# A change to a kernel

A Trainium2 kernel in Tile. Each change is traced through the code before it is run; then its result is given, and at the end why.

## The inputs

From the reference program:

~~~python
D_MODEL = 1024
BATCH = 1
SEQ = 512
DEPTH = 1
A_HEADS = 4
A_HEAD_DIM = 128
IDX_HEADS = 8
IDX_DIM = 64
TOPK_MAX = 256
B_HEADS = 4
B_KEY_DIM = 128
B_VAL_DIM = 128
B_CHUNK = 64
C_HEADS = 4
C_Q_RANK = 384
C_KV_RANK = 256
C_NOPE = 128
C_ROPE = 64
C_V = 128
ROPE_THETA = 10000.0
REL_BUCKETS = 32
REL_MAX_DIST = 128
D_FF = -(-8 * D_MODEL // (3 * 256)) * 256
QBLOCK = 128
EPS = 1e-6
N_BRANCH = 3
NEG_BIG = -1e30
LB_FLOOR = 1e-30
A_WIDTH = A_HEADS * A_HEAD_DIM
B_WIDTH = B_HEADS * B_VAL_DIM
C_WIDTH = C_HEADS * C_V
IN_SPLITS = (A_HEADS * A_HEAD_DIM, A_HEAD_DIM, A_HEAD_DIM,
             IDX_HEADS * IDX_DIM, IDX_DIM, IDX_HEADS,
             B_HEADS * B_KEY_DIM, B_HEADS * B_KEY_DIM,
             B_HEADS * B_VAL_DIM, B_HEADS * B_VAL_DIM,
             C_Q_RANK, C_KV_RANK, C_ROPE,
             N_BRANCH * D_MODEL)
IN_COLS = sum(IN_SPLITS)
kernel_name = 'hybrid_dsa_hgrn2_mla_block'
_drawn_inputs = setup_inputs
def setup_inputs(seed: int = 0) -> dict:
    key = jax.random.key(seed)
    ks = jax.random.split(key, 24)
    f32 = jnp.float32
    res_scale = (2 * DEPTH) ** -0.5
    def dense(k, shape, fan_in, scale=1.0):
        return jax.random.normal(k, shape, f32) * (scale * fan_in ** -0.5)
    def gain(k, shape):
        return 1.0 + 0.02 * jax.random.normal(k, shape, f32)
    x = jax.random.normal(ks[0], (BATCH, SEQ, D_MODEL), f32)
    offset = jax.random.randint(ks[1], (BATCH, 1), 0, 4096, dtype=jnp.int32)
    positions = offset + jnp.arange(SEQ, dtype=jnp.int32)[None, :]
    return {
        'x': x,
        'positions': positions,
        'w_in': dense(ks[2], (DEPTH, D_MODEL, IN_COLS), D_MODEL),
        'w_up_a': dense(ks[3], (DEPTH, A_WIDTH, D_MODEL), A_WIDTH),
        'w_up_b': dense(ks[4], (DEPTH, B_WIDTH, D_MODEL), B_WIDTH),
        'w_up_c': dense(ks[5], (DEPTH, C_WIDTH, D_MODEL), C_WIDTH),
        'w_out': dense(ks[6], (DEPTH, D_MODEL, D_MODEL), D_MODEL, res_scale),
        'mla_q_norm': gain(ks[7], (DEPTH, C_Q_RANK)),
        'mla_w_qb': dense(ks[8], (DEPTH, C_Q_RANK, C_HEADS * (C_NOPE + C_ROPE)), C_Q_RANK),
        'mla_kv_norm': gain(ks[9], (DEPTH, C_KV_RANK)),
        'mla_w_kvb': dense(ks[10], (DEPTH, C_KV_RANK, C_HEADS * (C_NOPE + C_V)), C_KV_RANK),
        'hgrn_lb_logits': 0.5 * jax.random.normal(ks[11], (DEPTH, B_HEADS * B_KEY_DIM), f32),
        'hgrn_out_norm': gain(ks[12], (DEPTH, B_VAL_DIM)),
        'rel_bias': 0.5 * jax.random.normal(ks[13], (REL_BUCKETS, A_HEADS), f32),
        'attn_norm': gain(ks[14], (DEPTH, D_MODEL)),
        'ffn_norm': gain(ks[15], (DEPTH, D_MODEL)),
        'w_ffn_gate': dense(ks[16], (DEPTH, D_MODEL, D_FF), D_MODEL),
        'w_ffn_up': dense(ks[17], (DEPTH, D_MODEL, D_FF), D_MODEL),
        'w_ffn_down': dense(ks[18], (DEPTH, D_FF, D_MODEL), D_FF, res_scale),
        'final_norm': gain(ks[19], (D_MODEL,)),
    }
def setup_inputs(seed=0):
    import zlib
    import numpy as np
    out = dict(_drawn_inputs(seed))
    spreads = {}
    factors = {'mla_q_norm': 8.0,
     'mla_kv_norm': 8.0,
     'hgrn_out_norm': 8.0,
     'attn_norm': 4.17,
     'ffn_norm': 5.267,
     'final_norm': 8.049,
     'rel_bias': 2.987}
    for name, (base, spread) in spreads.items():
        noise = np.random.default_rng([zlib.crc32(name.encode()), seed]).standard_normal(out[name].shape)
        drawn = base * np.exp(spread * noise) if base else spread * noise
        out[name] = __import__('jax').numpy.asarray(drawn.astype(out[name].dtype))
    for name, factor in factors.items():
        out[name] = (out[name] * factor).astype(out[name].dtype)
    return out
~~~

## The kernel

This version passes the check below. Parts that the changes do not touch are left out, as marked.

~~~python
from contextlib import ExitStack
import numpy as np
import concourse.bass as bass
import concourse.tile as tile
from concourse import mybir
from concourse._compat import with_exitstack
F32 = mybir.dt.float32
F32R = mybir.dt.float32r
I32 = mybir.dt.int32
I8 = mybir.dt.int8
BF16 = mybir.dt.bfloat16
AF = mybir.ActivationFunctionType
ALU = mybir.AluOpType
PSUM = bass.MemoryType.PSUM
T = 512
NT = 4
D = 1024
NF = 22
NG = 37
WARM = 11
PLAIN = (0, 1, 2, 13)
SLACK = 500.0
EPS = 1e-6
NEG = -1e30
GONE = -3e38
INV_FREQ = ['0x1.0000000000000p+0', '0x1.7ff2220000000p-1', '0x1.1feb340000000p-1', '0x1.afd1360000000p-2',
# ... lines 27 to 30 left out
            '0x1.9e7c6e0000000p-9', '0x1.36d21a0000000p-9', '0x1.d22a500000000p-10', '0x1.5d931c0000000p-10',
            '0x1.0624de0000000p-10', '0x1.8929180000000p-11', '0x1.26d42c0000000p-11', '0x1.ba2e4c0000000p-12',
            '0x1.4b96be0000000p-12', '0x1.f150280000000p-13', '0x1.74eea60000000p-13', '0x1.17a8e40000000p-13']
TWO_PI = (6.28125, 0.0019378662109375, -2.559031372584286e-06)
INV_TWO_PI = 0.15915494309189535
ROUND = 12582912.0
LOG_STEP = 7.694373607635498
LOG_SCALE = 0.0625 * float(np.exp(-0.504 / LOG_STEP))
PI_F = 3.1415925
C_AQ, C_AK, C_AV, C_IQ, C_IK, C_BQ, C_BF, C_BI, C_BG, C_CQ, C_CKV, C_KPE, C_G = (
    0, 512, 640, 768, 1280, 1352, 1864, 2376, 2888, 3400, 3784, 4040, 4104)
def _consts():
    f = np.zeros((128, 512 + 32), np.float32)
    p = np.arange(128)
    f[:, 384:512] = np.where(p[None, :] <= p[:, None], 0.0, NEG)
    f[:, 512:544] = np.array([float.fromhex(v) for v in INV_FREQ], np.float32)[None, :]
    lv = np.zeros((128, 5, 16), np.int32)
    q = np.arange(32)
    for n in range(5):
        h = 1 << n
        s, t = p[:, None] % 32, q[q % (2 * h) >= h][None, :]
        lv[:, n] = (s // (2 * h) == t // (2 * h)) & (s % (2 * h) < h)
    return f, lv.reshape(128, 80)
class Buf:
    def __init__(self, plan, cls, shape, dt, name):
        self.cls, self.shape, self.dt = cls, tuple(shape), dt
        self.slot, self.real, self.left, self.free_at, self.log = None, None, 0, 0.0, []
        plan.count += 1
        self.name = f"{name}_{plan.count}"
class View:
    def __init__(self, buf, idx, steps=()):
        self.buf, self.idx, self.steps = buf, idx, steps
    @property
    def shape(self):
        return (128,) + self.idx.shape
    def __getitem__(self, key):
        key = key if isinstance(key, tuple) else (key,)
        return View(self.buf, self.idx[key[1:]], self.steps + (lambda a: a[key],))
    def rearrange(self, pattern, **sizes):
        left, right = (p.strip() for p in pattern.split("->"))
        def groups(side):
            out, depth = [], None
            for w in side.replace("(", " ( ").replace(")", " ) ").split()[1:]:
                if w == "(":
                    depth = []
                elif w == ")":
                    out.append(depth)
                    depth = None
                elif depth is not None:
                    depth.append(w)
                else:
                    out.append([w])
            return out
        known = dict(sizes)
        for grp, n in zip(groups(left), self.idx.shape):
            for w in grp:
                if w in known:
                    n //= known[w]
            for w in grp:
                known.setdefault(w, n)
        atoms = [w for grp in groups(left) for w in grp]
        order = [atoms.index(w) for grp in groups(right) for w in grp]
        idx = self.idx.reshape([known[w] for w in atoms]).transpose(order)
        idx = idx.reshape([int(np.prod([known[w] for w in grp])) for grp in groups(right)])
        return View(self.buf, idx, self.steps + (lambda a: a.rearrange(pattern, **sizes),))
    def part(self, a, b):
        return View(self.buf, self.idx, self.steps + (lambda v: v[a:b],))
    def bitcast(self, dt):
        return View(self.buf, self.idx, self.steps + (lambda a: a.bitcast(dt),))
    def to_broadcast(self, shape):
        return View(self.buf, np.broadcast_to(self.idx, shape[1:]), self.steps + (lambda a: a.to_broadcast(shape),))
    def real(self):
        b = self.buf
        if b.real is None:
            pool, tag = b.slot
            b.real = pool.tile([128, *b.shape], b.dt, tag=tag, name=b.name)
        a = b.real
        for s in self.steps:
            a = s(a)
        return a
class Op:
    __slots__ = ("choices", "prio", "deps", "users", "ready", "bufs", "start", "end", "engine", "late")
TABLES = (AF.Exp, AF.Ln, AF.Sigmoid, AF.Silu, AF.Sin)
class Plan:
    LIMIT = {"sw": 18, "sf": 5, "fs": 8, "mm": 4, "up": 2, "ot": 2, "s": 3, "t": 3, "wh": 2, "wl": 2, "whx": 1, "wlx": 1,
             "sm": 5, "pT": 5, "mux": 5, "dist": 1, "bucket": 1, "bits": 1, "ah": 5, "al": 5}
    def __init__(self, slots):
        self.slots, self.ops, self.shift, self.count, self.gate = slots, [], 0, 0, None
    def tile(self, cls, shape, dt=F32, name="", tag=None):
        b = Buf(self, cls, shape, dt, name)
        b.tag = tag or cls
        return View(b, np.arange(int(np.prod(shape))).reshape(shape))
    def engine(self, name):
        plan = self
        class E:
            def __getattr__(self, method):
                return lambda *a, **k: plan.add([(name, method, a, k)])
        return E()
    def add(self, choices):
        op = Op()
        op.choices, op.prio = choices, self.shift + len(self.ops)
        op.deps, op.users, op.ready, op.bufs, op.late = set(), [], 0.0, [], 0
        _, method, a, k = choices[0]
        args = list(a) + list(k.values())
        outs = [k[n] for n in ("out", "accum_out") if n in k]
        if "out" not in k:
            outs.append(a[0])
        for v in args:
            if not isinstance(v, View):
                continue
            write = any(v is o for o in outs)
            b = v.buf
            mask = 0
            for i in np.unique(v.idx // 64) if b.cls != "bank" else (0,):
                mask |= 1 << int(i)
            keep = []
            for other, m, w in b.log:
                if m & mask and (write or w) and other is not op:
                    op.deps.add(other)
                if not (write and m | mask == mask):
                    keep.append((other, m, w))
            keep.append((op, mask, write))
            b.log = keep
            if b not in op.bufs:
                op.bufs.append(b)
                b.left += 1
        if self.gate:
            op.deps.add(self.gate)
        for d in op.deps:
            d.users.append(op)
        op.late = len(op.deps)
        self.ops.append(op)
        return op
    @staticmethod
    def cost(engine, method, a, k):
# ... lines 166 to 171 left out
        if engine == "PE":
            rhs = a[2]
            n = rhs.idx.size
            if method == "transpose":
                return 109.0
            if rhs.buf.dt == F32R:
                return n / 2.4 + 3 if n >= 256 else n * 4 / 2.4
            return n * 4 / 2.4
        if engine == "ACT":
            return n / 1.2 + (52 if psum else 93) + 93 * sum(isinstance(k.get(x), View) for x in ("scale", "bias")) + (92 if "accum_out" in k else 0)
        if engine == "DVE":
            if method == "reciprocal":
                return n * 8 / 0.96 + 68
            one = method in ("tensor_copy", "tensor_scalar") and not psum
            return n / (1.92 if one else 0.96) + 68 + (60 if method == "scalar_tensor_tensor" else 0)
        if method == "tensor_tensor" and k.get("op") == ALU.pow:
            return 165.0 * n + 300
        if method == "tensor_scalar":
            return n * 2.5 + 176 if k["op0"] in (ALU.is_le, ALU.is_equal, ALU.is_ge) else n * 0.832 + 162
        return n * 2.105 + 147
    def run(self):
        LAT = {"PE": 190.0, "SP": 0.0}
        engines = ("PE", "DVE", "ACT", "Pool", "SP")
        clock = {e: 0.0 for e in engines}
        avail = {e: [] for e in engines}
        dma, table = 0.0, None
        for op in self.ops:
            if not op.late:
                for c in op.choices:
                    avail[c[0]].append(op)
        order = []
        free = {c: [(0.0, s) for s in v] for c, v in self.slots.items()}
        held = {}
        left = len(self.ops)
        queue = sorted((o for o in self.ops if o.choices[0][0] == "SP"), key=lambda o: o.prio)
        def room(op):
            t = 0.0
            for b in op.bufs:
                if b.slot is None:
                    if not free[b.cls] or held.get(b.tag, 0) >= self.LIMIT.get(b.tag, 99):
                        return None
                    t = max(t, min(f for f, _ in free[b.cls]))
            return t
        while left:
            best = None
            for e in engines:
                tf = clock[e]
                opts = []
                for op in avail[e] if e != "SP" else queue[0:1]:
                    if op.late:
                        continue
                    r = room(op)
                    if r is not None:
                        opts.append((max(tf, op.ready, r), op.prio, op))
                if not opts:
                    continue
                o = min(opts, key=lambda o: o[:2])
                if best is None or o[0] < best[0]:
                    best = (o[0], e, o[2])
# ... lines 231 to 241 left out
            if e == "ACT" and len(c[2]) > 2 and c[2][2] in TABLES and c[2][2] != table:
                table = c[2][2]
                dur += 1280.0
            if e == "SP":
                queue.pop(0)
                clock[e] = start + 460.0
                dma = max(dma, start + 1100.0) + dur
                end = dma + 910.0
            else:
# ... lines 251 to 253 left out
                avail[x[0]].remove(op)
            for b in op.bufs:
                if b.slot is None:
                    i = min(range(len(free[b.cls])), key=lambda i: free[b.cls][i][0])
                    b.slot = free[b.cls].pop(i)[1]
                    held[b.tag] = held.get(b.tag, 0) + 1
                b.left -= 1
                b.free_at = max(b.free_at, end + LAT.get(e, 130.0))
                if not b.left:
                    free[b.cls].append((b.free_at, b.slot))
                    held[b.tag] -= 1
            for u in op.users:
                same = any(x[0] == e for x in u.choices)
                u.ready = max(u.ready, end + (0.0 if same and e == "PE" else LAT.get(e, 130.0)) + (
                    SLACK if not same and u.choices[0][0] == "PE" else 0.0))
                u.late -= 1
                if not u.late:
                    for x in u.choices:
                        avail[x[0]].append(u)
            order.append((op, c))
            left -= 1
        return order
    def emit(self, nc):
        real = {"PE": nc.tensor, "DVE": nc.vector, "ACT": nc.scalar, "Pool": nc.gpsimd, "SP": nc.sync}
        fix = lambda v: v.real() if isinstance(v, View) else v
        for op, (e, method, a, k) in self.run():
            getattr(real[e], method)(*[fix(v) for v in a], **{n: fix(v) for n, v in k.items()})
@with_exitstack
def block_kernel(ctx: ExitStack, tc: tile.TileContext, x, positions, w_in, w_up_a, w_up_b, w_up_c, w_out, mla_q_norm,
                 mla_w_qb, mla_kv_norm, mla_w_kvb, hgrn_lb_logits, hgrn_out_norm, rel_bias, attn_norm, ffn_norm,
                 w_ffn_gate, w_ffn_up, w_ffn_down, final_norm, consts_f, consts_i, out):
    nc = tc.nc
    slots = {}
    for cls, n in (("st", 24), ("raw", 3), ("big", 10), ("hT", 2), ("g", NG), ("bank", 8)):
        pool = ctx.enter_context(tc.tile_pool(name="p_" + cls, bufs=1, **(dict(space=PSUM) if cls == "bank" else {})))
        slots[cls] = [(pool, f"{cls}{i}") for i in range(n)]
    cpool = ctx.enter_context(tc.tile_pool(name="cpool", bufs=1))
    plan = Plan(slots)
    V, A, P, PE, SP = (plan.engine(e) for e in ("DVE", "ACT", "Pool", "PE", "SP"))
    names = [0]
    def nm(s):
        names[0] += 1
        return f"{s}{names[0]}"
    def g(shape=(128, 512), dt=F32, name="g"):
        return plan.tile("g", shape[1:], dt, name)
    def o8(dt=F32R, name="o8"):
        return plan.tile("big", (4, 512), dt, name, tag="o8")
    def st(n=1, name="st"):
        return plan.tile("st", (n,), F32, name)
    def const(shape, dt=F32, name="c"):
        v = plan.tile(nm("const"), shape, dt, name)
        slots[v.buf.cls] = [(cpool, v.buf.cls)]
        v.buf.left = 1
        return v
    def bank(tag, shape=(128, 512)):
        return plan.tile("bank", shape[1:], F32, "ps", tag=tag)
    f32 = lambda ap: ap.bitcast(F32)
    def bcast(ap_1d, n):
        return bass.AP(tensor=ap_1d.tensor, offset=ap_1d.offset, ap=[[0, 128], [1, n]])
    xt = []
    def load_x(t):
        xa = g(name="xa")
        xb = g(name="xb")
        SP.dma_start(xa, x[0, t * 128:(t + 1) * 128, 0:512])
        SP.dma_start(xb, x[0, t * 128:(t + 1) * 128, 512:1024])
        xt.append((xa, xb))
    ident = const((128,), F32, "ident")
    P.memset(ident, 0.0)
    P.affine_select(out=ident, in_=ident, compare_op=ALU.not_equal, fill=1.0, base=0, pattern=[[-1, 128]],
                    channel_multiplier=1)
    warm = bank("t")
    for _ in range(WARM):
        PE.matmul(warm[:, 0:128], ident, ident, start=True, stop=True)
    mhalf = const((8,), F32, "mhalf")
    P.memset(mhalf, -0.5)
    load_x(0)
    gn = (g(name="gna"), g(name="gnb"))
    for i in range(2):
        SP.dma_start(gn[i], bcast(attn_norm[0, i * 512:(i + 1) * 512], 512))
    class W:
        pass
    def unit(segs, kt, width, tag=""):
        w = W()
        w.kt = kt
        w.hi = plan.tile("big", (kt, width), F32R, "whi", tag="wh" + tag)
        w.lo = plan.tile("big", (kt, width), F32R, "wlo", tag="wl" + tag)
        kk = max(1, min(kt, 1024 // width))
        while kt % kk:
            kk -= 1
        for k0 in range(0, kt, kk):
            n = min(kk, kt - k0)
            raw = plan.tile("raw", (n, width), F32, "raw")
            for src, c0 in segs:
                cols = src.shape[-1] if len(src.shape) == 2 else src.shape[-1] * src.shape[-2]
                s = src[k0 * 128:(k0 + n) * 128]
                if len(src.shape) == 2:
                    SP.dma_start(raw[:, :, c0:c0 + cols], s.rearrange("(k p) c -> p k c", p=128))
                else:
                    for k in range(n):
                        SP.dma_start(
                            raw[:, k, c0:c0 + cols].rearrange("p (a b) -> p a b", b=src.shape[-1]),
                            s[k * 128:(k + 1) * 128])
            A.copy(w.hi[:, k0:k0 + n], raw)
            V.tensor_sub(w.lo[:, k0:k0 + n], raw, f32(w.hi[:, k0:k0 + n]))
        return w
    def mm3(o, lh, ll, rh, rl, first, last):
        PE.matmul(o, lh, rh, start=first, stop=False)
        PE.matmul(o, lh, rl, start=False, stop=False)
        PE.matmul(o, ll, rh, start=False, stop=last)
    def colsA(o, w, c0, h, kt, tt=slice(0, 512)):
        for k in range(kt):
            mm3(o[:, tt], w.hi[:, k, c0:c0 + 128], w.lo[:, k, c0:c0 + 128], h[0][:, k, tt], h[1][:, k, tt], k == 0,
                k == kt - 1)
    def rowsB(o, h, t, w, c0, n, kt, k0=0, first=True, last=True):
        tt = slice(t * 128, (t + 1) * 128)
        for k in range(kt):
            mm3(o, h[0][:, k0 + k, tt], h[1][:, k0 + k, tt], w.hi[:, k, c0:c0 + n], w.lo[:, k, c0:c0 + n],
                first and k == 0, last and k == kt - 1)
    def rstd(m, n, name="r"):
        r = st(n, name)
        P.tensor_tensor(r, m, mhalf[:, 0:n], op=ALU.pow)
        return r
    def rms2(ss, name):
        m = st(1, "ms")
        V.scalar_tensor_tensor(m, ss[:, 0:1], EPS, ss[:, 1:2], op0=ALU.add, op1=ALU.add)
        return rstd(m, 1, name)
    def rms(ss, n, name):
        m = st(n, "ms")
        V.tensor_scalar(m, ss, EPS, None, op0=ALU.add)
        return rstd(m, n, name)
    def split_ps(hi_ap, lo_ap, pst):
        A.copy(hi_ap, pst)
        V.tensor_sub(lo_ap, pst, f32(hi_ap))
    hT = (plan.tile("hT", (8, 512), F32R, "hT_hi"), plan.tile("hT", (8, 512), F32R, "hT_lo"))
# ... lines 388 to 405 left out
    def src(c0, n):
        return wi[:, c0:c0 + n]
# ... lines 408 to 414 left out
    def rows_group(segs, width, put):
        pst = [bank("mm") for _ in range(NT)]
        nk = min(8, 2048 // width)
        while 8 % nk:
            nk -= 1
        for k0 in range(0, 8, nk):
            w = unit([(s[k0 * 128:(k0 + nk) * 128], c) for s, c in segs], nk, width)
            for t in range(NT):
                rowsB(pst[t][:, :width], hT, t, w, 0, width, nk, k0=k0, first=k0 == 0, last=k0 + nk == 8)
        for t in range(NT):
            put(t, pst[t])
    ikh = g(dt=F32R, name="ikh")
    ikl = (g(dt=F32R, name="ike"), g(dt=F32R, name="iko"))
    def two_parts(hi, los, pt, tt):
        A.copy(hi[:, tt], pt)
        for e, lo in enumerate(los):
            a, b = (0, 64) if e == 0 else (64, 128)
            V.tensor_sub(lo[:, tt].part(a, b), pt.part(a, b), f32(hi[:, tt]).part(a, b))
    def zeros(los):
        for e, lo in enumerate(los):
            for c in range(0, 512, 256):
                A.copy(lo[:, c:c + 256].part(*((64, 128), (0, 64))[e]), cm[:, 0:256].part(*((64, 128), (0, 64))[e]))
    def put1(t, p):
        A.copy(va[:, t], p[:, 0:128])
        ikz = g((128, 2, 64), name="ikz")
        for e in range(2):
            A.copy(ikz[:, e], p[:, 128:192])
        A.copy(iw[:, t], p[:, 192:200])
        A.copy(kpn[:, t], p[:, 200:264])
        pt = bank("t", (128, 128))
        PE.transpose(pt, ikz.rearrange("p a b -> p (a b)"), ident)
        two_parts(ikh, ikl, pt, slice(t * 128, (t + 1) * 128))
    def put4(t, p):
        cq[t] = g((128, 384), name="cq")
        A.copy(cq[t], p[:, 0:384])
    def put3(t, p):
        ckk[t] = g((128, 256), name="ckk")
        A.copy(ckk[t], p[:, 0:256])
    cqp = [bank("mm") for _ in range(NT)]
    wcq = []
    def cq_half(e):
        wcq.append(unit([(src(C_CQ, 384)[512 * e:512 * e + 512], 0)], 4, 384))
    def cq_mm(t, e):
        rowsB(cqp[t][:, :384], hT, t, wcq[e], 0, 384, 4, k0=4 * e, first=e == 0, last=e == 1)
# ... lines 459 to 481 left out
    SP.dma_start(invf, consts_f[:, 512:544])
    ci = const((5, 16), I8, "ci")
    cw = g((128, 5, 16), I32, "cw")
    SP.dma_start(cw.rearrange("p a b -> p (a b)"), consts_i)
    A.copy(ci, cw)
    id32 = const((1, 32), F32, "id32")
    for i in range(4):
        A.copy(id32[:, 0].part(32 * i, 32 * i + 32), ident[:, 32 * i:32 * i + 32].part(32 * i, 32 * i + 32))
    pos_i = const((4,), I32, "pos_i")
    SP.dma_start(pos_i, positions[0].rearrange("(a p) -> p a", p=128))
    posr_i = g(dt=I32, name="posr_i")
    SP.dma_start(posr_i, bass.AP(tensor=positions.tensor, offset=positions.offset, ap=[[0, 128], [1, 512]]))
    rb = const((32, 4), F32, "rb")
    SP.dma_start(rb.rearrange("p b h -> p (b h)"),
                 bass.AP(tensor=rel_bias.tensor, offset=rel_bias.offset, ap=[[0, 128], [1, 128]]))
    lbl = const((4,), F32, "lbl")
    SP.dma_start(lbl, hgrn_lb_logits[0].rearrange("(a p) -> p a", p=128))
    hgn = const((1,), F32, "hgn")
    SP.dma_start(hgn, hgrn_out_norm[0].rearrange("(p a) -> p a", a=1))
    qng = g((128, 384), name="qng")
    SP.dma_start(qng, bcast(mla_q_norm[0], 384))
    kvg = g((128, 256), name="kvg")
    SP.dma_start(kvg, bcast(mla_kv_norm[0], 256))
    zeros(ikl)
    rows_group([(src(C_AV, 128), 0), (src(C_IK, 72), 128), (src(C_KPE, 64), 200)], 264, put1)
    pos_f = const((4,), F32, "pos_f")
    V.tensor_copy(pos_f, pos_i)
    posr = g(name="posr")
    V.tensor_copy(posr, posr_i)
    sncs = g((128, 2, 4, 32), name="sncs")
    sn, cs = sncs[:, 0], sncs[:, 1]
    ang = g((128, 4, 32), name="ang")
    for t in range(NT):
        V.tensor_scalar(ang[:, t], invf, pos_f[:, t:t + 1], None, op0=ALU.mult)
    kk_ = g((128, 4, 32), name="kk")
    V.tensor_scalar(kk_, ang, INV_TWO_PI, ROUND, op0=ALU.mult, op1=ALU.add)
    V.tensor_scalar(kk_, kk_, ROUND, None, op0=ALU.subtract)
    for c in TWO_PI:
        V.scalar_tensor_tensor(ang, kk_, -c, ang, op0=ALU.mult, op1=ALU.add)
    V.tensor_scalar(ang, ang, PI_F, -PI_F, op0=ALU.min, op1=ALU.max)
    A.activation(sn, ang, AF.Sin)
    A.activation(cs, ang, AF.Sin, scale=0.5)
    V.tensor_mul(cs, cs, cs)
    V.tensor_scalar(cs, cs, -2.0, 1.0, op0=ALU.mult, op1=ALU.add)
    lbe = const((4,), F32, "lbe")
    V.tensor_sub(lbe, lbl, lbl)
    A.activation(lbe, lbe, AF.Exp)
    lbr = const((4,), F32, "lbr")
    V.reciprocal(lbr, lbe)
    V.tensor_mul(lbe, lbe, lbr)
    lb = const((4,), F32, "lb")
    V.tensor_sub(lb, lbe, lbe)
    lbm = const((4,), F32, "lbm")
    V.tensor_scalar(lbm, lb, 1e-30, None, op0=ALU.max)
    om = const((4,), F32, "om")
    V.tensor_scalar(om, lb, -1.0, 1.0, op0=ALU.mult, op1=ALU.add)
    rbd = const((16, 4), F32, "rbd")
    rb2 = rb.rearrange("p (k two) h -> p k two h", two=2)
    V.tensor_sub(rbd, rb2[:, :, 1], rb2[:, :, 0])
    cqT = (o8(name="cqT_hi"), o8(name="cqT_lo"))
    ckT = (o8(name="ckT_hi"), o8(name="ckT_lo"))
    kph = g(dt=F32R, name="kph")
    kpl = (g(dt=F32R, name="kpe"), g(dt=F32R, name="kpo"))
    zeros(kpl)
    def rope(dst, a, heads, t):
        c = cs[:, t:t + 1].to_broadcast([128, heads, 32]) if heads > 1 else cs[:, t:t + 1]
        s = sn[:, t:t + 1].to_broadcast([128, heads, 32]) if heads > 1 else sn[:, t:t + 1]
        tmp = g((128, heads, 64), name="rt")
        V.tensor_mul(dst[:, :, 0:32], a[:, :, 0:32], c)
        V.tensor_mul(tmp[:, :, 0:32], a[:, :, 32:64], s)
        V.tensor_mul(dst[:, :, 32:64], a[:, :, 32:64], c)
        V.tensor_mul(tmp[:, :, 32:64], a[:, :, 0:32], s)
        V.tensor_sub(dst[:, :, 0:32], dst[:, :, 0:32], tmp[:, :, 0:32])
        V.tensor_add(dst[:, :, 32:64], dst[:, :, 32:64], tmp[:, :, 32:64])
# ... lines 556 to 593 left out
    IDX_SCALE = float(np.float32((64 ** -0.5) * (8 ** -0.5)))
    for i in range(1, NT):
        S = 128 * (i + 1)
        sc = g(name="score")
        score[i] = sc
        for h in range(8):
            p = bank("s")
            q = iqT[h][:, i * 128:(i + 1) * 128]
            PE.matmul(p[:, :S], q, ikh[:, :S], start=True, stop=False)
            PE.matmul(p[:, :S], q, ikl[h % 2][:, :S], start=False, stop=True)
            rl = g(name="rl")
            A.activation(rl[:, :S], p[:, :S], AF.Relu)
            if h == 0:
                V.tensor_scalar(sc[:, :S], rl[:, :S], iw[:, i, 0:1], None, op0=ALU.mult)
            else:
                V.scalar_tensor_tensor(sc[:, :S], rl[:, :S], iw[:, i, h:h + 1], sc[:, :S], op0=ALU.mult, op1=ALU.add)
        V.scalar_tensor_tensor(sc[:, :S], sc[:, :S], IDX_SCALE, cm[:, 512 - S:512], op0=ALU.mult, op1=ALU.add)
    def topk_round(i):
        S = 128 * (i + 1)
        m8 = st(8, "m8")
        V.max(m8, score[i][:, :S])
        V.match_replace(score[i][:, :S], m8, score[i][:, :S], GONE)
    bias = {}
    def bias_unit(parts, heads):
        n = sum(128 * (i + 1) for i, _ in parts)
        d = plan.tile("g", (512,), F32, "dist", tag="dist")[:, :n]
        for i, c in parts:
            V.tensor_scalar(d[:, c:c + 128 * (i + 1)], posr[:, 0:128 * (i + 1)], -1.0, pos_f[:, i:i + 1], op0=ALU.mult,
                            op1=ALU.add)
        b = plan.tile("g", (512,), F32, "bucket", tag="bucket")[:, :n]
        V.tensor_scalar(b, d, 16.0, LOG_SCALE, op0=ALU.max, op1=ALU.mult)
        A.activation(b, b, AF.Ln)
        V.tensor_scalar(b, b, LOG_STEP, ROUND, op0=ALU.mult, op1=ALU.add)
        V.tensor_scalar(b, b, ROUND, 0.0, op0=ALU.subtract, op1=ALU.max)
        V.tensor_scalar(d, d, 0.0, 16.0, op0=ALU.max, op1=ALU.min)
        V.scalar_tensor_tensor(b, b, 15.0, d, op0=ALU.min, op1=ALU.add)
        bits = plan.tile("g", (4, 512), I8, "bits", tag="bits")
        for k in (4, 3, 2, 1):
            V.tensor_scalar(bits[:, k - 1, :n], b, float(1 << k), None, op0=ALU.is_ge)
            V.scalar_tensor_tensor(b, bits[:, k - 1, :n], -float(1 << k), b, op0=ALU.mult, op1=ALU.add)
        per = 512 // n
        for h0 in range(0, 4, per):
            stack = []
            for k in range(16):
                leaf = plan.tile("g", (per, n), F32, "mux", tag="mux" if k else "g")
                for e in range(per):
                    dk, tk = rbd[:, k, h0 + e:h0 + e + 1], rb[:, 2 * k, h0 + e:h0 + e + 1]
                    plan.add([("ACT", "activation", (leaf[:, e], b, AF.Identity), dict(scale=dk, bias=tk)),
                              ("DVE", "tensor_scalar", (leaf[:, e], b, dk, tk), dict(op0=ALU.mult, op1=ALU.add))])
                stack.append(leaf)
                lev = 0
                while k >> lev & 1:
                    top = stack.pop()
                    m = bits[:, lev:lev + 1, :n]
                    V.copy_predicated(stack[-1], m.to_broadcast([128, per, n]) if per > 1 else m, top)
                    lev += 1
            for e in range(per):
                for i, c in parts:
                    bias[h0 + e, i] = stack[0][:, e, c:c + 128 * (i + 1)]
    def block_mask(i):
        S = 128 * (i + 1)
        if i == 0:
            n = cm[:, 384:512]
        else:
            n = g(name="neg")[:, :S]
            V.tensor_scalar(n, score[i][:, :S], -2e38, NEG, op0=ALU.is_gt, op1=ALU.mult)
        for h in range(4):
            V.tensor_add(bias[h, i], bias[h, i], n)
    plan.shift += 1000000
    for i in range(1, NT):
        for _ in range(16):
            topk_round(i)
    plan.shift -= 1000000
    def background(fn, *a):
        plan.shift += 1000000
        plan.gate = plan.ops[-1]
        fn(*a)
        plan.gate = None
        plan.shift -= 1000000
    background(bias_unit, [(3, 0)], range(4))
    SC_C = float(np.float32(192 ** -0.5))
    wq = mla_w_qb[0].rearrange("k (h c) -> k h c", c=192)
    wk = mla_w_kvb[0].rearrange("k (h c) -> k h c", c=256)
    w = unit([(wq[:, :, 0:128], 0)], 3, 512)
    qnT = []
    for h in range(4):
        p = bank("mm")
        colsA(p, w, 128 * h, cqT, 3)
        q = g(name="qnT")
        A.activation(q, p, AF.Copy, scale=SC_C)
        qnT.append(q)
    w = unit([(wk[:, :, 0:128], 0)], 2, 512)
    knT = []
# ... lines 687 to 719 left out
    def soft(p, i, addend=None):
        S = 128 * (i + 1)
        s = plan.tile("g", (512,), F32, "sm", tag="sm")
# ... lines 723 to 738 left out
        pT = plan.tile("g", (512,), F32, "pT", tag="pT")
        A.copy(pT[:, :S], pt[:, :S])
        return pT
    def attend(h, logits, addend, value, dst):
        ot = bank("ot")
        for i in range(NT):
            S = 128 * (i + 1)
            p = bank("s")
            logits(p, i, S)
            pT = soft(p, i, addend(i, S))
            for j in range(i + 1):
                PE.matmul(ot[:, i * 128:(i + 1) * 128], value(j), pT[:, j * 128:(j + 1) * 128], start=j == 0,
                          stop=j == i)
        split_ps(dst[0][:, h], dst[1][:, h], ot)
    background(bias_unit, [(2, 0), (0, 384)], range(4))
    ocT = (o8(name="oc_hi"), o8(name="oc_lo"))
    def c_logits(h):
        def f(p, i, S):
            tt = slice(i * 128, (i + 1) * 128)
            n = max(S, 256)
            PE.matmul(p[:, :n], qpT[:, h, tt], kph[:, :n], start=True, stop=False)
            PE.matmul(p[:, :n], qpT[:, h, tt], kpl[h % 2][:, :n], start=False, stop=False)
            PE.matmul(p[:, :S], qnT[h][:, tt], knT[h][:, :S], start=False, stop=True)
        return f
    for h in range(4):
        attend(h, c_logits(h), lambda i, S: cm[:, 512 - S:512], lambda j, h=h: vc[j][:, h * 128:(h + 1) * 128], ocT)
    fT, kT, qT = {}, {}, {}
    def b_f(h, p):
        fT[h] = g(name="fT")
        kT[h] = g(name="kT")
        A.activation(fT[h], p, AF.Sigmoid)
        A.activation(kT[h], p, AF.Sigmoid, scale=-1.0)
        V.tensor_scalar(fT[h], fT[h], om[:, h:h + 1], lbm[:, h:h + 1], op0=ALU.mult, op1=ALU.add)
        V.tensor_scalar(kT[h], kT[h], om[:, h:h + 1], None, op0=ALU.mult)
    def b_q(h, p):
        qT[h] = g(name="qT")
        A.activation(qT[h], p, AF.Copy, scale=float(np.float32(128 ** -0.5)))
    def put2(t, p):
        bi[t] = g(name="bi")
        A.copy(bi[t], p)
    def put5(t, p):
        bgt[t] = g(name="bgt")
        A.activation(bgt[t], p, AF.Silu)
    background(bias_unit, [(1, 0)], range(4))
    rows_group([(src(C_BI, 512), 0)], 512, put2)
    rows_group([(src(C_BG, 512), 0)], 512, put5)
    obT = (o8(name="ob_hi"), o8(name="ob_lo"))
    def hgrn_pair(hs):
        qp, at, ac, tt_ = {}, {}, {}, {}
        for h in hs:
# ... lines 789 to 792 left out
            for c in range(4):
                for i in range(4):
                    m = 128 * c + 32 * i
                    PE.matmul(pd[:, c].part(32 * i, 32 * i + 32), kT[h][:, m:m + 32], qT[h][:, m:m + 32], start=True,
                              stop=True)
            V.tensor_mul(ac[h], pd, id32.to_broadcast([128, 4, 32]))
# ... lines 799 to 852 left out
        for h in hs:
# ... lines 854 to 883 left out
            pf = pt.rearrange("p a b -> p (a b)")
            A.activation(obT[0][:, h], pf, AF.Copy, scale=hgn)
            V.scalar_tensor_tensor(obT[1][:, h], pf, hgn, f32(obT[0][:, h]), op0=ALU.mult, op1=ALU.subtract)
    for pr in range(2):
        w = unit([(src(C_BF + 256 * pr, 256), 0)], 8, 256)
# ... lines 889 to 892 left out
        w = unit([(src(C_BQ + 256 * pr, 256), 0)], 8, 256)
        for c in range(2):
            p = bank("mm")
            colsA(p, w, 128 * c, hT, 8)
            b_q(2 * pr + c, p)
        hgrn_pair((2 * pr, 2 * pr + 1))
    aqT = []
    for u in range(2):
        w = unit([(src(C_AQ + 256 * u, 256), 0)], 8, 256)
        for c in range(2):
            p = bank("mm")
            colsA(p, w, 128 * c, hT, 8)
            q = g(name="aqT")
            A.activation(q, p, AF.Copy, scale=float(np.float32(128 ** -0.5)))
            aqT.append(q)
    w = unit([(src(C_AK, 128), 0)], 8, 128)
    p = bank("mm")
# ... lines 910 to 912 left out
    mixed = [None] * 8
    def branch(n, wu, o, first):
        wuu = None
        for u in range(4):
# ... lines 917 to 938 left out
    def a_logits(h):
        def f(p, i, S):
            PE.matmul(p[:, :S], aqT[h][:, i * 128:(i + 1) * 128], akT[:, :S], start=True, stop=True)
        return f
    for h in range(4):
        attend(h, a_logits(h), lambda i, S, h=h: bias[h, i], lambda j: va[:, j], oaT)
# ... lines 945 to 951 left out
    def acc8(hi_of, lo_of, wsrc, nk, tail):
        us = nk // 2
        held = []
        for u in range(us):
            w = unit([(wsrc[u * 256:(u + 1) * 256], 0)], 2, 1024)
            if u >= us - tail:
                held.append((u, w))
                continue
            for t in range(NT):
                for half in range(2):
                    yield_mm(t, half, [(u, w)], u == 0, False, hi_of, lo_of)
        return held
    def yield_mm(t, half, lst, first, last, hi_of, lo_of):
        tt = slice(t * 128, (t + 1) * 128)
        cc = slice(half * 512, (half + 1) * 512)
        for n, (u, w) in enumerate(lst):
            for k in range(2):
                kk = 2 * u + k
                mm3(banks[half][t], hi_of(kk)[:, tt], lo_of(kk)[:, tt], w.hi[:, k, cc], w.lo[:, k, cc],
                    first and n == 0 and k == 0, last and n == len(lst) - 1 and k == 1)
    mh = lambda k: mx[k // 4][0][:, k % 4]
    ml = lambda k: mx[k // 4][1][:, k % 4]
    held = acc8(mh, ml, w_out[0], 8, 2)
# ... lines 975 to 977 left out
    h2 = (plan.tile("hT", (8, 512), F32R, "h2_hi"), plan.tile("hT", (8, 512), F32R, "h2_lo"))
    hf = [plan.tile("big", (8, 256), F32, "hf", tag="o8") for _ in range(2)]
# ... lines 980 to 990 left out
    ff = {}
    def ffn_mm(f, parts):
        if f not in ff:
            w = unit([(w_ffn_gate[0][:, f * 128:(f + 1) * 128], 0), (w_ffn_up[0][:, f * 128:(f + 1) * 128], 128)], 8, 256,
                     "x" if f < 2 else "")
            ff[f] = (w, bank("mm"), bank("mm"))
        w, p1, p2 = ff[f]
        for tt in parts:
            colsA(p1, w, 0, h2, 8, tt)
            colsA(p2, w, 128, h2, 8, tt)
# ... lines 1001 to 1003 left out
    def sums():
        y = [[hf[t][:, 4 * k:4 * k + 4] for t in range(2)] for k in range(2)]
        t12 = plan.tile("big", (2, 4, 256), F32, "t12", tag="o8")
        t34 = plan.tile("big", (2, 4, 256), F32, "t34", tag="o8")
# ... lines 1008 to 1012 left out
        for n, tf in enumerate((t12, t34)):
            hi = plan.tile("big", (2, 4, 256), F32R, "th", tag="o8")
            lo = plan.tile("big", (2, 4, 256), F32R, "tl", tag="o8")
# ... lines 1016 to 1020 left out
    def block(k, t):
        return h2[0][:, k, t], h2[1][:, k, t]
    def ffn_seven(wsrc, f, tsum):
        t1, t2, t3, t4 = tsum
        x = []
        for e in range(2):
            raw = plan.tile("raw", (4, 256), F32, "raw")
            SP.dma_start(raw, wsrc[0][512 * e:512 * e + 512, f * 128:f * 128 + 256].rearrange("(k p) c -> p k c", p=128))
            x.append([raw[:, :, 0:128], raw[:, :, 128:256]])
        def two(v):
            hi = plan.tile("g", (4, 128), F32R, "sh", tag="sw")
            lo = plan.tile("g", (4, 128), F32R, "sl", tag="sw")
            A.copy(hi, v)
            V.tensor_sub(lo, v, f32(hi))
            return hi, lo
        def add(method, a, b):
            o = plan.tile("g", (4, 128), F32, "sf", tag="sf")
            getattr(V, method)(o, a, b)
            return o
        def prod(o, wt, h):
            for k in range(4):
                mm3(o, wt[0][:, k], wt[1][:, k], h[0][:, k], h[1][:, k], k == 0, k == 3)
# ... lines 1043 to 1084 left out
        parts = (a[:, 0:256], a[:, 256:512], b[:, 0:256], b[:, 256:512])
# ... lines 1086 to 1097 left out
    def a_part(k, e):
        if k not in ahl:
            hi = plan.tile("g", (512,), F32R, "ah", tag="ah")
            lo = plan.tile("g", (512,), F32R, "al", tag="al")
            A.copy(hi, act[k])
            V.tensor_sub(lo, act[k], f32(hi))
            ahl[k] = (hi, lo)
        return ahl[k][e]
    banks = [[bank("mm") for _ in range(NT)], [bank("s"), bank("s"), bank("t"), bank("t")]]
    ah = lambda k: a_part(k, 0)
    al = lambda k: a_part(k, 1)
    held = acc8(ah, al, w_ffn_down[0], NF, 2)
# ... lines 1110 to 1136 left out
_INS = ['x', 'positions', 'w_in', 'w_up_a', 'w_up_b', 'w_up_c', 'w_out', 'mla_q_norm', 'mla_w_qb', 'mla_kv_norm',
        'mla_w_kvb', 'hgrn_lb_logits', 'hgrn_out_norm', 'rel_bias', 'attn_norm', 'ffn_norm', 'w_ffn_gate', 'w_ffn_up',
        'w_ffn_down', 'final_norm']
def kernel(**inputs):
# ... lines 1141 to 1143 left out
    arrays, args = {}, []
    given = [(n, np.ascontiguousarray(inputs[n])) for n in _INS] + list(zip(("consts_f", "consts_i"), _consts()))
    for name, a in given:
        arrays[f"in_{name}"] = a
        args.append(nc.dram_tensor(f"in_{name}", a.shape, mybir.dt.from_np(a.dtype), kind="ExternalInput").ap())
    args.append(nc.dram_tensor("out_0", (1, T, D), F32, kind="ExternalOutput").ap())
# ... lines 1150 to 1154 left out
~~~

## The check

Each version is built for the chip and then run in the instruction-level simulator with its race detector on. The run must end, and the outputs must be finite and agree with the reference within bounds. A version can fail by a data race, a semaphore race, a deadlock, NaN or inf, wrong values, a read of memory that it has not written, or a refusal by the build. The simulator fills memory that was never written with NaN and refuses most reads of bytes that still belong to an earlier tile. Tile gives a tile its slot at its first write; tiles of one tag take their slots in the order in which the code first writes them, while other ready work may be reordered; a deadlock over slots is found when the kernel is built. The race detector takes semaphore waits and drains, with what follows from them, as order. Queue order serves between TensorE's matmuls and transposes, except in the row-tile case below; on another engine it does not order a compute instruction's write after an earlier compute instruction's read, whatever the distance. It also counts as data races, when nothing orders them, two engines on one PSUM bank and 32-partition quadrant, reads included; two matmuls from different row tiles of one tiling mode into one bank and quadrant; and two Pool instructions in which different Q7 cores both read or both write the same 16 partitions, the cores being counted from each operand's start partition. A wait on an engine's compute instruction covers its earlier compute instructions. Most reads of SBUF or PSUM bytes last written under another tensor's name are refused, padding included.

## Change 1, to the kernel above

~~~diff
--- before.py
+++ after.py
@@ -34,16 +34,19 @@
 TWO_PI = (6.28125, 0.0019378662109375, -2.559031372584286e-06)
 INV_TWO_PI = 0.15915494309189535
 ROUND = 12582912.0
-LOG_STEP = 7.694373607635498
-LOG_SCALE = 0.0625 * float(np.exp(-0.504 / LOG_STEP))
+BOUNDS = tuple(range(1, 17)) + tuple(int(np.ceil(16 * 8 ** (k / 16))) for k in range(1, 16))
+TL = 640
 PI_F = 3.1415925
 C_AQ, C_AK, C_AV, C_IQ, C_IK, C_BQ, C_BF, C_BI, C_BG, C_CQ, C_CKV, C_KPE, C_G = (
     0, 512, 640, 768, 1280, 1352, 1864, 2376, 2888, 3400, 3784, 4040, 4104)
 def _consts():
-    f = np.zeros((128, 512 + 32), np.float32)
+    f = np.zeros((128, 512 + 32 + TL), np.float32)
     p = np.arange(128)
     f[:, 384:512] = np.where(p[None, :] <= p[:, None], 0.0, NEG)
     f[:, 512:544] = np.array([float.fromhex(v) for v in INV_FREQ], np.float32)[None, :]
+    d = 511 - np.arange(TL)
+    f[:32, 544:] = p[:32, None] == np.sum(d[None, :] >= np.array(BOUNDS)[:, None], 0)[None, :]
+    f[32, 544:1056] = np.arange(512)
     lv = np.zeros((128, 5, 16), np.int32)
     q = np.arange(32)
     for n in range(5):
@@ -113,7 +116,7 @@
 TABLES = (AF.Exp, AF.Ln, AF.Sigmoid, AF.Silu, AF.Sin)
 class Plan:
     LIMIT = {"sw": 18, "sf": 5, "fs": 8, "mm": 4, "up": 2, "ot": 2, "s": 3, "t": 3, "wh": 2, "wl": 2, "whx": 1, "wlx": 1,
-             "sm": 5, "pT": 5, "mux": 5, "dist": 1, "bucket": 1, "bits": 1, "ah": 5, "al": 5}
+             "sm": 5, "pT": 5, "ah": 5, "al": 5}
     def __init__(self, slots):
         self.slots, self.ops, self.shift, self.count, self.gate = slots, [], 0, 0, None
     def tile(self, cls, shape, dt=F32, name="", tag=None):
@@ -132,8 +135,9 @@
         op.deps, op.users, op.ready, op.bufs, op.late = set(), [], 0.0, [], 0
         _, method, a, k = choices[0]
         args = list(a) + list(k.values())
-        outs = [k[n] for n in ("out", "accum_out") if n in k]
-        if "out" not in k:
+        outs = [k[n] for n in ("out", "accum_out") if n in k] + k.get("outs", [])
+        args += k.get("outs", [])
+        if "out" not in k and "outs" not in k:
             outs.append(a[0])
         for v in args:
             if not isinstance(v, View):
@@ -184,6 +188,8 @@
                 return n * 8 / 0.96 + 68
             one = method in ("tensor_copy", "tensor_scalar") and not psum
             return n / (1.92 if one else 0.96) + 68 + (60 if method == "scalar_tensor_tensor" else 0)
+        if method == "branch":
+            return 1500.0
         if method == "tensor_tensor" and k.get("op") == ALU.pow:
             return 165.0 * n + 300
         if method == "tensor_scalar":
@@ -277,6 +283,9 @@
         real = {"PE": nc.tensor, "DVE": nc.vector, "ACT": nc.scalar, "Pool": nc.gpsimd, "SP": nc.sync}
         fix = lambda v: v.real() if isinstance(v, View) else v
         for op, (e, method, a, k) in self.run():
+            if method == "branch":
+                k["body"](nc, *[fix(v) for v in a], *[fix(v) for v in k["outs"]])
+                continue
             getattr(real[e], method)(*[fix(v) for v in a], **{n: fix(v) for n, v in k.items()})
 @with_exitstack
 def block_kernel(ctx: ExitStack, tc: tile.TileContext, x, positions, w_in, w_up_a, w_up_b, w_up_c, w_out, mla_q_norm,
@@ -324,6 +333,12 @@
     warm = bank("t")
     for _ in range(WARM):
         PE.matmul(warm[:, 0:128], ident, ident, start=True, stop=True)
+    dpool = ctx.enter_context(tc.tile_pool(name="dpool", bufs=1, space=bass.MemoryType.DRAM))
+    def dram(n, name):
+        v = plan.tile(nm("dram"), (n,), F32, name)
+        slots[v.buf.cls] = [(dpool, v.buf.cls)]
+        v.buf.left = 1
+        return v
     mhalf = const((8,), F32, "mhalf")
     P.memset(mhalf, -0.5)
     load_x(0)
@@ -494,6 +509,22 @@
     rb = const((32, 4), F32, "rb")
     SP.dma_start(rb.rearrange("p b h -> p (b h)"),
                  bass.AP(tensor=rel_bias.tensor, offset=rel_bias.offset, ap=[[0, 128], [1, 128]]))
+    rbk = const((4,), F32, "rbk")
+    SP.dma_start(rbk.part(0, 32), rel_bias)
+    oh = (g(name="oh"), g((128, 128), name="oh"))
+    tb = (g(name="tb"), g((128, 128), name="tb"))
+    table, skew = dram(TL, "table"), dram(4 * TL, "skew")
+    for n, (a, b) in enumerate(((0, 512), (512, TL))):
+        SP.dma_start(oh[n].part(0, 32), consts_f[0:32, 544 + a:544 + b])
+        p = bank("t")[:, 0:b - a].part(0, 4)
+        PE.matmul(p, rbk.part(0, 32), oh[n].part(0, 32), start=True, stop=True)
+        A.copy(tb[n].part(0, 4), p)
+        SP.dma_start(table[:, a:b].part(0, 4), tb[n].part(0, 4))
+    SP.dma_start(skew, View(table.buf, table.idx, (
+        lambda a: bass.AP(tensor=a.tensor, offset=a.offset, ap=[[0, 128], [1, 4 * TL]]),)))
+    line = g(name="line")
+    SP.dma_start(line, bass.AP(tensor=consts_f.tensor, offset=consts_f.offset + 32 * consts_f.shape[1] + 544,
+                               ap=[[0, 128], [1, 512]]))
     lbl = const((4,), F32, "lbl")
     SP.dma_start(lbl, hgrn_lb_logits[0].rearrange("(a p) -> p a", p=128))
     hgn = const((1,), F32, "hgn")
@@ -508,6 +539,12 @@
     V.tensor_copy(pos_f, pos_i)
     posr = g(name="posr")
     V.tensor_copy(posr, posr_i)
+    ext = [const((1,), F32, "ext") for _ in range(2)]
+    odd = const((1,), I32, "odd")
+    jkp = g(name="jkp")
+    for e, u, v in ((ext[0], posr, line), (ext[1], line, posr)):
+        V.tensor_tensor_reduce(out=jkp, in0=u, in1=v, scale=1.0, scalar=-3e38, op0=ALU.subtract, op1=ALU.max, accum_out=e)
+    V.scalar_tensor_tensor(odd, ext[0], -1.0, ext[1], op0=ALU.mult, op1=ALU.not_equal)
     sncs = g((128, 2, 4, 32), name="sncs")
     sn, cs = sncs[:, 0], sncs[:, 1]
     ang = g((128, 4, 32), name="ang")
@@ -535,9 +572,6 @@
     V.tensor_scalar(lbm, lb, 1e-30, None, op0=ALU.max)
     om = const((4,), F32, "om")
     V.tensor_scalar(om, lb, -1.0, 1.0, op0=ALU.mult, op1=ALU.add)
-    rbd = const((16, 4), F32, "rbd")
-    rb2 = rb.rearrange("p (k two) h -> p k two h", two=2)
-    V.tensor_sub(rbd, rb2[:, :, 1], rb2[:, :, 0])
     cqT = (o8(name="cqT_hi"), o8(name="cqT_lo"))
     ckT = (o8(name="ckT_hi"), o8(name="ckT_lo"))
     kph = g(dt=F32R, name="kph")
@@ -614,42 +648,45 @@
         V.max(m8, score[i][:, :S])
         V.match_replace(score[i][:, :S], m8, score[i][:, :S], GONE)
     bias = {}
-    def bias_unit(parts, heads):
-        n = sum(128 * (i + 1) for i, _ in parts)
-        d = plan.tile("g", (512,), F32, "dist", tag="dist")[:, :n]
-        for i, c in parts:
-            V.tensor_scalar(d[:, c:c + 128 * (i + 1)], posr[:, 0:128 * (i + 1)], -1.0, pos_f[:, i:i + 1], op0=ALU.mult,
-                            op1=ALU.add)
-        b = plan.tile("g", (512,), F32, "bucket", tag="bucket")[:, :n]
-        V.tensor_scalar(b, d, 16.0, LOG_SCALE, op0=ALU.max, op1=ALU.mult)
-        A.activation(b, b, AF.Ln)
-        V.tensor_scalar(b, b, LOG_STEP, ROUND, op0=ALU.mult, op1=ALU.add)
-        V.tensor_scalar(b, b, ROUND, 0.0, op0=ALU.subtract, op1=ALU.max)
-        V.tensor_scalar(d, d, 0.0, 16.0, op0=ALU.max, op1=ALU.min)
-        V.scalar_tensor_tensor(b, b, 15.0, d, op0=ALU.min, op1=ALU.add)
-        bits = plan.tile("g", (4, 512), I8, "bits", tag="bits")
-        for k in (4, 3, 2, 1):
-            V.tensor_scalar(bits[:, k - 1, :n], b, float(1 << k), None, op0=ALU.is_ge)
-            V.scalar_tensor_tensor(b, bits[:, k - 1, :n], -float(1 << k), b, op0=ALU.mult, op1=ALU.add)
-        per = 512 // n
-        for h0 in range(0, 4, per):
-            stack = []
-            for k in range(16):
-                leaf = plan.tile("g", (per, n), F32, "mux", tag="mux" if k else "g")
-                for e in range(per):
-                    dk, tk = rbd[:, k, h0 + e:h0 + e + 1], rb[:, 2 * k, h0 + e:h0 + e + 1]
-                    plan.add([("ACT", "activation", (leaf[:, e], b, AF.Identity), dict(scale=dk, bias=tk)),
-                              ("DVE", "tensor_scalar", (leaf[:, e], b, dk, tk), dict(op0=ALU.mult, op1=ALU.add))])
-                stack.append(leaf)
-                lev = 0
-                while k >> lev & 1:
-                    top = stack.pop()
-                    m = bits[:, lev:lev + 1, :n]
-                    V.copy_predicated(stack[-1], m.to_broadcast([128, per, n]) if per > 1 else m, top)
-                    lev += 1
-            for e in range(per):
-                for i, c in parts:
-                    bias[h0 + e, i] = stack[0][:, e, c:c + 128 * (i + 1)]
+    def load_bias():
+        b3 = [g(name="bias3") for _ in range(4)]
+        b20 = [g(name="bias2") for _ in range(4)]
+        b1 = [g((128, 2, 256), name="bias1") for _ in range(2)]
+        for h in range(4):
+            bias[h, 3], bias[h, 2], bias[h, 0] = b3[h], b20[h][:, 0:384], b20[h][:, 384:512]
+            bias[h, 1] = b1[h // 2][:, h % 2]
+        keys = [(h, i) for i in (3, 2, 1, 0) for h in range(4)]
+        for h, i in keys:
+            S = 128 * (i + 1)
+            first = TL * h + 511 - 128 * i
+            SP.dma_start(bias[h, i], View(skew.buf, np.arange(S), (
+                lambda a, first=first, S=S: bass.AP(tensor=a.tensor, offset=a.offset + first,
+                                                    ap=[[4 * TL - 1, 128], [1, S]]),)))
+        scr = [g(name="scr") for _ in range(4)]
+        def general(nc, odd, posr, pos_f, rb, *tiles):
+            q = nc.gpsimd
+            for v in tiles[:4]:
+                q.memset(v[:, 0:1], 0.0)
+            r = q.value_load(odd[0:1, 0:1])
+            with tc.If(r != 0):
+                for i in range(NT):
+                    S = 128 * (i + 1)
+                    d, w, e, u = (v[:, :S] for v in tiles[:4])
+                    q.tensor_scalar(d, posr[:, :S], -1.0, pos_f[:, i:i + 1], op0=ALU.mult, op1=ALU.add)
+                    bh = [t for t, k in zip(tiles[4:], keys) if k[1] == i]
+                    for h in range(4):
+                        q.tensor_scalar(bh[h], d, 1.0, rb[:, 0, h:h + 1], op0=ALU.is_lt, op1=ALU.mult)
+                    q.tensor_scalar(w, d, float(BOUNDS[0]), None, op0=ALU.is_ge)
+                    for k in range(1, 32):
+                        if k < 31:
+                            q.tensor_scalar(e, d, float(BOUNDS[k]), None, op0=ALU.is_ge)
+                            q.tensor_tensor(w, w, e, op=ALU.subtract)
+                        for h in range(4):
+                            q.tensor_scalar(u, w, rb[:, k, h:h + 1], None, op0=ALU.mult)
+                            q.tensor_tensor(bh[h], bh[h], u, op=ALU.add)
+                        w, e = e, w
+        plan.add([("Pool", "branch", (odd, posr, pos_f, rb), dict(
+            body=general, outs=scr + [bias[k] for k in keys]))])
     def block_mask(i):
         S = 128 * (i + 1)
         if i == 0:
@@ -670,7 +707,6 @@
         fn(*a)
         plan.gate = None
         plan.shift -= 1000000
-    background(bias_unit, [(3, 0)], range(4))
     SC_C = float(np.float32(192 ** -0.5))
     wq = mla_w_qb[0].rearrange("k (h c) -> k h c", c=192)
     wk = mla_w_kvb[0].rearrange("k (h c) -> k h c", c=256)
@@ -750,7 +786,6 @@
                 PE.matmul(ot[:, i * 128:(i + 1) * 128], value(j), pT[:, j * 128:(j + 1) * 128], start=j == 0,
                           stop=j == i)
         split_ps(dst[0][:, h], dst[1][:, h], ot)
-    background(bias_unit, [(2, 0), (0, 384)], range(4))
     ocT = (o8(name="oc_hi"), o8(name="oc_lo"))
     def c_logits(h):
         def f(p, i, S):
@@ -779,7 +814,6 @@
     def put5(t, p):
         bgt[t] = g(name="bgt")
         A.activation(bgt[t], p, AF.Silu)
-    background(bias_unit, [(1, 0)], range(4))
     rows_group([(src(C_BI, 512), 0)], 512, put2)
     rows_group([(src(C_BG, 512), 0)], 512, put5)
     obT = (o8(name="ob_hi"), o8(name="ob_lo"))
@@ -896,6 +930,7 @@
             colsA(p, w, 128 * c, hT, 8)
             b_q(2 * pr + c, p)
         hgrn_pair((2 * pr, 2 * pr + 1))
+    load_bias()
     aqT = []
     for u in range(2):
         w = unit([(src(C_AQ + 256 * u, 256), 0)], 8, 256)
~~~

### Trace

1. Hunks in order.
- Constants: `LOG_STEP`, `LOG_SCALE` go; `BOUNDS` (31 values) and `TL = 640` come.
- `_consts`: `f` widens to 1184 columns; rows 0..31 of 544:1184 hold a one-hot, row 32 of 544:1056 holds 0..511.
- `LIMIT`: tags `mux`, `dist`, `bucket`, `bits` go.
- `add`, `cost`, `emit`: an op named `branch` with an `outs` list, emitted through `body`.
- `dpool`: a DRAM pool, helper `dram`.
- `rbk`, `oh`, `tb`, `table`, `skew`, `line`: two matmuls into `bank("t")`, copies, DMAs through DRAM.
- `ext`, `odd`, `jkp`: two `tensor_tensor_reduce` and one `scalar_tensor_tensor` on DVE.
- `rbd` goes.
- `bias_unit` becomes `load_bias`: 10 bias tiles, 16 DMAs, 4 `scr` tiles, Pool `value_load` and `tc.If`.
- Three `background(bias_unit, ...)` calls go; `load_bias()` follows the last `hgrn_pair`.

2. Does the table reproduce the old buckets? 16·8^(k/16) for k = 1..15 is 18.2, 20.7, 23.6, 26.9, 30.6, 34.9, 39.7, 45.3, 51.5, 58.7, 66.8, 76.1, 86.7, 98.7, 112.4; none is near an integer. The ceilings are 19, 21, 24, 27, 31, 35, 40, 46, 52, 59, 67, 77, 87, 99, 113. The bucket is the count of bounds ≤ d: d = 0 gives 0, d = 16 gives 16, d = 19 gives 17, d = 511 gives 31, d < 0 gives 0. The old code gave min(d,16) + min(floor(7.694·ln(d/16)), 15); at d = 19, 7.694·0.172 = 1.32 gives 17, at d = 113, 15.04 gives 31. The two agree.

3. The matmuls. `rbk.part(0, 32)` is [32, 4] = `rel_bias`; `oh[0].part(0, 32)` is [32, 512], `oh[1]` [32, 128]. The output is [4, 512] and [4, 128], `start=True, stop=True`, at most 2 KiB per partition, one bank each. Both operands and the output start at partition 0, which fits the tile-position rule in the Trainium skill, "TensorE: Matmul & The Clock Gate". Each `bank("t")` is a new tile with ACT as sole reader. `A.copy(tb[n].part(0, 4), p)` and the DMA out touch only rows 0..3, all written. Entry [h, c] is `rel_bias[bucket(511 − c), h]`.

4. `skew`. `table` is [128, 640] in DRAM; rows 0..3 get columns 0:512 and 512:640. The source pattern `[[0, 128], [1, 4 * TL]]` reads flat 0..2559, exactly rows 0..3. A repeated source is allowed by the Trainium skill, "DMA: Bandwidth & Descriptors"; the destination names each element once. The same page warns that one queue does not order two DMAs. Here the hand-built pattern keeps `tensor=a.tensor` and `a.offset` of the pool tile, and `View(table.buf, table.idx, ...)` puts the read after both writes in the plan. Whether Tile attaches the wait to such a pattern is not in the printed lines; this stays the open risk.

5. The skewed loads. The address for partition p, column j is `first` + 2559p + j = 2560p + 640h + (511 − 128i − p + j). The table column c gives d = 511 − c = 128i + p − j, query minus key.
- (h, i) = (0, 3): `first` = 127, S = 512; c runs from 0 (p = 127, j = 0) to 638 (p = 0, j = 511).
- (2, 1): `first` = 1663, S = 256; c from 256 to 638.
- (3, 0): `first` = 2431; the last address is 2431 + 2559·127 + 127 = 327551, below 128·2560 = 327680.

No c leaves 0..639, so no head or row is crossed. The odd step is on the DRAM side; the SBUF side is a plain slice. `b20[h]` is covered by 0:384 and 384:512, `b1` by its two halves, so `block_mask` reads only loaded bytes.

6. `odd`. `line` starts at flat 32·1184 + 544, row 32, values 0..511. `posr` is offset + j. `ext[0]` = max(posr − line) = offset, `ext[1]` = −offset, exact below 2^24. Then (`ext[0]`·−1) ≠ `ext[1]` is 0 on all partitions. All inputs start at partition 0. `jkp` is written twice on DVE under one tile name, a dependency that Tile records. The write is int32 from a compare, 4 bytes to SBUF. The Trainium skill does not say whether `tensor_tensor_reduce` takes `subtract` with `max`.

7. The branch. `r = 0`, so the body of `tc.If(r != 0)` does not run, and the loaded bias stands. `value_load` reads `odd[0:1, 0:1]`, written in step 6. The four `q.memset(v[:, 0:1], 0.0)` stand before the `If`, so each `scr` tile gets its slot by a first write outside the block. All Pool operands are in SBUF from partition 0, so core k keeps partitions 16k..16k+15 in every operand. Among the neighbours on Pool are the `rstd` calls on `st` tiles, other bytes. The body holds 4·(1+4+1+60+248) = 1256 instructions, each a `tensor_scalar` or `tensor_tensor` of kinds that `cost` lists for Pool. Were it run, `w` at k is [bucket = k] after the subtraction and `w, e = e, w` carries the next threshold; k = 31 uses `BOUNDS[30]`. That is right as well.

8. Ordering around the block. `outs` includes all 16 bias views, so `add` marks them written: the branch follows the 16 DMAs and `block_mask` follows the branch. `choices[0]` has `a[0] = odd`, and the new `"outs" not in k` keeps it a read. The head of `cost` is left out; the `branch` return comes after it.

9. Can slots deadlock? Each slot is its own tag with `bufs=1`, and `emit` writes in a simulated order in which a slot is freed before reuse. The block is scheduled as one unit and needs `posr`, 10 bias tiles and 4 `scr` tiles, 15 of 37 `g` slots. Every earlier holder of those slots ends before it in that order, so no cycle forms. The SP queue takes `queue[0:1]` by priority: the bias DMAs need 10 free slots after `hgrn_pair`, while 3 `score` tiles and `posr` are held, and they wait on no later SP op. Before, the same 10 bias tiles were held through HGRN; now they are not, which lowers the peak. `dram` sets `left = 1`, so those slots are never freed.

10. Removed work. `rbd` had only `bias_unit` as reader. `background` keeps `plan.gate`, now unused in the printed lines. The bias waits move from `copy_predicated` to the DMAs and the block. The `Ln` use goes. SBUF growth is `rbk`, two `ext` and `odd`, less `rbd` (256 bytes), and is small.

11. Weighing. Indices, bounds and values close in steps 2 to 6, first writes in steps 3, 5 and 7. No printed line gives a certain fault. The riskiest new access is the read of `table` and `skew` through hand-built patterns; it should be closed by `tensor=a.tensor` on the pool tile, with the two `table[:, a:b].part(0, 4)` writes covering all it reads. Next come a refusal of `tensor_tensor_reduce` or `value_load`, and semaphore handling across the skipped `If`. The version is expected to pass.

Verdict before the run: it passes the check (chance of passing: 60 in 100).

### Result

The version deadlocked.

~~~text
DeadlockException: Deadlock detected!
Tile scr_689_2465 (needed by I-2469, InstMemset from kernel.py::669) is waiting for a slot of tag 'g1' of pool 'p_g' (bufs=1); all of that tag's slots are held by posr_130_325.
Tile ac_559_3769 (needed by I-3770, InstTensorTensor from kernel.py::289) is waiting for a slot of tag 'g21' of pool 'p_g' (bufs=1); all of that tag's slots are held by scr_686_2462.
Tile raw_701_4105 (needed by I-4106, InstDMACopy from kernel.py::289) is waiting for a slot of tag 'raw0' of pool 'p_raw' (bufs=1); all of that tag's slots are held by raw_692_2420.
If the tiles on a line above must be live at the same time, raise bufs= for their tag or give some of them another tag.
  line 1185, in kernel: with tile.TileContext(nc) as tc:
~~~

## Trying a fix

The memset of `scr_689` waits for `g1`, held by `posr_130`, which the same branch reads afterwards inside `tc.If`; neither can go first. The assignment is made in `run`: one loop over `op.bufs` both takes and returns slots. With `bias_unit` gone, the branch is the last printed reader of `posr`, listed before the four `scr` views. `posr` reaches `left == 0`, returns `g1`, and the fourth `scr` takes it. `room` allowed this, since it tests every new buffer against the same single free slot. Each `scr`, used once, is returned just as early and could be handed out twice. The `ac_559` line waits on `scr_686`; the `raw_701` line is likely a consequence. Change 1 first printed an op with four new `g` buffers. Allocation must precede every return, and `room` must count.

~~~diff
--- before.py
+++ after.py
@@ -212,10 +212,11 @@
         queue = sorted((o for o in self.ops if o.choices[0][0] == "SP"), key=lambda o: o.prio)
         def room(op):
-            t = 0.0
+            t, need = 0.0, {}
             for b in op.bufs:
                 if b.slot is None:
-                    if not free[b.cls] or held.get(b.tag, 0) >= self.LIMIT.get(b.tag, 99):
+                    n = need[b.cls] = need.get(b.cls, 0) + 1
+                    if len(free[b.cls]) < n or held.get(b.tag, 0) >= self.LIMIT.get(b.tag, 99):
                         return None
-                    t = max(t, min(f for f, _ in free[b.cls]))
+                    t = max(t, sorted(f for f, _ in free[b.cls])[n - 1])
             return t
         while left:
@@ -264,4 +265,5 @@
                     b.slot = free[b.cls].pop(i)[1]
                     held[b.tag] = held.get(b.tag, 0) + 1
+            for b in op.bufs:
                 b.left -= 1
                 b.free_at = max(b.free_at, end + LAT.get(e, 130.0))
~~~

All four `scr` tiles now take slots that were free before the branch, distinct from each other and from `posr`, so the printed cycle cannot arise. No SBUF is added. The new risk is that the branch waits until four of the 37 `g` slots are free together; if the plan stalls first, `best` stays `None`. Ending HGRN should release enough. Faults hidden until now, in the skipped `If` or the DRAM patterns, weigh more. Chance of passing: 62 in 100.

The patched version passed the check.

The run confirms that the planner's allocation was the fault and that the plan still completes with four slots asked for; the patched version was not run on a chip. The patch cures the fault for the check and keeps all of change 1. The two hunks ran only together, so neither is proven needed alone. The try's "Allocation must precede every return" is stricter than the printed lines ask: with the count in `room`, the branch starts only when four slots are already free, and the loop takes the slot with the earliest `free_at`, while a slot returned within the op gets at least `end + LAT`. The split alone would find `free[b.cls]` empty wherever `room` let the op through with too few slots.

## Why change 1 failed

The rule comes from Tile's slots: a tag with `bufs=1` serves one live tile, released only after all its accessors, so a tile may not reuse the slot of a tile that the same op reads in the new tile's first write, or after it where that read cannot go first, as here with the reads inside `tc.If`. The one-loop planner was there before change 1. The printed ops of that version give their output as the first argument, so it was placed before any input was freed.

On a chip. The build stops while the instructions are being ordered, so no program exists and nothing reaches a chip.

On a chip. The build stops while the instructions are being ordered, so no program exists and nothing reaches a chip.

The trace in hindsight. Step 9 went wrong: "Every earlier holder of those slots ends before it in that order, so no cycle forms." It took the tiles to get distinct slots and never ran the printed slot loop for the branch, whose own input is one of those holders. Step 8 read `outs` but not its place in `args`, after `posr`.

Step 7's "each `scr` tile gets its slot" fails for the fourth. Step 9 also took the bias tiles as no longer held through HGRN; `Plan.run` reorders ops, and the message shows a tile of `hgrn_pair` waiting behind an `scr` tile, so the branch was placed before part of it.

The counts of steps 2, 5 and 7 hold. The lines behind the risks of step 11 (hand-built reads, `tensor_tensor_reduce`, `value_load`) stay in the patched version, so the check accepts them; that pass settles nothing about the chip. By step 7's own reading the body of the `If` is skipped with these inputs, so its arithmetic was not tested.

To carry over. When a change adds to a kernel's own slot planner an op that first writes several tiles of one class, run the take-and-free loop by hand in argument order, with every tile, read or written, whose last use is that op. Check that no new tile can receive a slot freed within that op, and that the room test counts all the new tiles.
